# A change to a kernel

A Trainium2 kernel in raw Bass. Each change is traced through the code before it is run; then its result is given, and at the end why.

## The inputs

From the reference program:

~~~python
D_MODEL = 1024
BATCH = 1
SEQ = 512
DEPTH = 2
DEC_BATCH = 8
DEC_SEQ = 16
PAST_LEN = 512
CHUNK = 64
QBLOCK = 128
N_A = DEPTH // 2
N_B = DEPTH - N_A
H_A = 4
DK_A = D_MODEL // 2 // H_A
DV_A = D_MODEL // H_A
KD_A = H_A * DK_A
VD_A = H_A * DV_A
GATE_RANK = 16
GATE_TAU = 16.0
IN_A = 2 * KD_A + 2 * VD_A + GATE_RANK
H_B = 8
NOPE = 128
ROPE = 64
V_B = D_MODEL // H_B
VD_B = H_B * V_B
Q_LORA = 384
KV_LORA = 256
IN_B = Q_LORA + VD_B
ROPE_BASE = 10000.0
EPS = 1e-6
kernel_name = "yoco_gla_mla_streaming_step"
_drawn_inputs = setup_inputs
def setup_inputs(seed: int = 0) -> dict:
    key = jax.random.key(seed)
    ks = jax.random.split(key, 24)
    f32 = jnp.float32
    def w(k, shape, fan_in):
        return jax.random.normal(k, shape, f32) * (fan_in ** -0.5)
    def g(k, shape):
        return 1.0 + 0.05 * jax.random.normal(k, shape, f32)
    return {
        "x_prompt": jax.random.normal(ks[0], (BATCH, SEQ, D_MODEL), f32),
        "x_sample": jax.random.normal(ks[1], (DEC_BATCH, DEC_SEQ, D_MODEL), f32),
        "state_gla": jax.random.normal(ks[2], (N_A, DEC_BATCH, H_A, DK_A, DV_A), f32),
        "cache_ckv": jax.random.normal(ks[3], (DEC_BATCH, PAST_LEN, KV_LORA), f32),
        "cache_krope": jax.random.normal(ks[4], (DEC_BATCH, PAST_LEN, ROPE), f32),
        "a_norm_pre": g(ks[5], (N_A, D_MODEL)),
        "a_w_in": w(ks[6], (N_A, D_MODEL, IN_A), D_MODEL),
        "a_w_gate2": w(ks[7], (N_A, GATE_RANK, KD_A), GATE_RANK),
        "a_b_gate": 0.1 * jax.random.normal(ks[8], (N_A, KD_A), f32),
        "a_head_norm": g(ks[9], (N_A, VD_A)),
        "a_w_out": w(ks[10], (N_A, VD_A, D_MODEL), VD_A),
        "a_norm_post": g(ks[11], (N_A, D_MODEL)),
        "kv_norm": g(ks[12], (D_MODEL,)),
        "kv_w_down": w(ks[13], (D_MODEL, KV_LORA + ROPE), D_MODEL),
        "kv_latent_norm": g(ks[14], (KV_LORA,)),
        "kv_w_uk": w(ks[15], (KV_LORA, H_B * NOPE), KV_LORA),
        "kv_w_uv": w(ks[16], (KV_LORA, VD_B), KV_LORA),
        "b_norm_pre": g(ks[17], (N_B, D_MODEL)),
        "b_w_in": w(ks[18], (N_B, D_MODEL, IN_B), D_MODEL),
        "b_q_norm": g(ks[19], (N_B, Q_LORA)),
        "b_w_uq": w(ks[20], (N_B, Q_LORA, H_B * (NOPE + ROPE)), Q_LORA),
        "b_w_out": w(ks[21], (N_B, VD_B, D_MODEL), VD_B),
        "b_norm_post": g(ks[22], (N_B, D_MODEL)),
    }
def setup_inputs(seed=0):
    import zlib
    import numpy as np
    out = dict(_drawn_inputs(seed))
    spreads = {}
    factors = {}
    for name, (base, spread) in spreads.items():
        noise = np.random.default_rng([zlib.crc32(name.encode()), seed]).standard_normal(out[name].shape)
        drawn = base * np.exp(spread * noise) if base else spread * noise
        out[name] = __import__('jax').numpy.asarray(drawn.astype(out[name].dtype))
    for name, factor in factors.items():
        out[name] = (out[name] * factor).astype(out[name].dtype)
    return out
~~~

## The kernel

This version passes the check below. Parts that the changes do not touch are left out, as marked.

~~~python
import concourse.bass as bass
from concourse import mybir
from contextlib import ExitStack
P = 128
D = 1024
KD = D // P
SEQ = 512
SB, SL = 8, 16
PAST = 512
NP = SEQ // P
NT = NP + 1
TOK = NT * P
HALF = TOK // 2
HA, DK, DV = 4, 128, 256
RANK = 16
HB, NOPE, ROPE, VB = 8, 128, 64, 128
RH = ROPE // 2
QL, KL = 384, 256
KQ, KC = QL // P, KL // P
EPS = 1e-6
NEG = -float(2 ** 120)
# ... lines 22 to 27 stand in the diff
Z_ORDER = (0, HA, 2, 3, 1)
EARLY_GATE = 2
EARLY_TILES = 3
def columns(sizes):
    out, at = {}, 0
# ... lines 33 to 38 left out
def slabs():
# ... lines 40 to 56 left out
    gb = {("gb", s): halves("b_w_in", QL + s * 256, "b_norm_pre") for s in range(4)}
# ... lines 58 to 69 left out
SLABS = slabs()
# ... lines 71 to 74 left out
PITCH = {name: 2 * VG if name == "v0g" else PIECE for name in SLABS}
# ... lines 76 to 83 left out
def slabs_before():
    held, out = {}, {}
    for name in SLABS:
        out[name] = list(dict.fromkeys(held[at] for at in sorted(halves_of(name)) if at in held))
        held.update((at, name) for at in halves_of(name))
    return out
BEFORE = slabs_before()
def steps():
    out = []
    def load(name):
        out.extend(("piece", name, j) for j in range(len(SLABS[name])))
# ... lines 95 to 108 left out
    for h in range(HA):
        last = h + 1 == HA
        if h:
            out += [("e", h)] + [("qp", h)] * (h > 1) + [("q", h), ("k", h), ("qlo", h), ("klo", h)]
            load(("g", h))
            out += [("v", h), ("kT", h), ("vs", h)]
        out += [("sc", h)]
        if not h:
# ... lines 117 to 124 stand in the diff
            out += [("gl", t) for t in range(EARLY_GATE, NT - 1)] + [("oT", 0), ("gl", NT - 1)]
            out += [("oT", t) for t in range(1, NT)]
            load(("wo", "A", 1))
        else:
            load(("v", h + 1))
            out += [("o", h), ("lds", h + 1)]
    project_out(out, load, "A")
    latent_layer(out, load)
    project_out(out, load, "B")
    return out
def project_out(out, load, ph):
# ... lines 136 to 140 left out
    else:
        out += [("so",), ("soh",)]
        load(("wo", ph, 2))
        out += [("y", ph, 1), ("ys", ph, 0)]
        load(("wo", ph, 3))
        out += [("ys", ph, 1), ("y", ph, 2), ("ys", ph, 2), ("sum", ph)]
    if ph == "B":
        for t in range(NT):
            out += [("yt", ph, t), ("r", ph, t), ("oy", t)]
        return
# ... lines 151 to 160 stand in the diff
            out += [("lc", t - 4)]
def latent_layer(out, load):
    out += [("lcn",)]
    load("kq")
    out += [("qa",), ("qas",)]
    load(("gb", 3))
    out += [("kq",), ("kqs",), ("cn",), ("och",), ("qs",)]
    load(("gb", 2))
# ... lines 169 to 186 left out
def prompt_heads(out, load):
    for h in range(-1, HB):
        if h >= 0:
            out += [("T", h, 0), ("T", h, 1)]
        if h + 1 < HB:
            out += [("S", h + 1, 0), ("S", h + 1, 1), ("N", h + 1, 0), ("N", h + 1, 1)]
        else:
            out += [("ct", 2), ("cr", 2), ("cs", 0), ("ss", 1)]
# ... lines 195 to 214 stand in the diff
            out += [("cs", b + 1)]
        if b + 2 < SB:
            out += [("ss", b + 2)]
        if b > SB - 3:
            out += [("y0", b - SB + 2)]
# ... lines 220 to 231 stand in the diff
    "och": ("sp",), "y0": ("pe", "act", "dve"), "oy": ("sp",), "keep": ("sp",), "ldk": ("sp",), "yt": ("pe", "act", "dve"), "sum": ("pool",), "xk": ("act", "dve"), "xn": ("act",), "vx": ("pe",), "rq": ("pool",), "rr": ("pool",), "plo": ("dve",), "g0x": ("act", "dve"), "gw": ("act", "dve"),
    "gf": ("dve",), "gfh": ("act",), "vo": ("act",), "gfl": ("dve",), "vg": ("act", "dve"), "glT": ("pe", "act"), "g0": ("pe", "act", "dve"), "em": ("act",), "xT": ("pe", "act", "dve"),
    "z": ("pe", "dve", "act"), "ln": ("act",), "lg": ("dve",), "lgh": ("act", "dve"), "qp": ("pe",), "rs": ("act",), "c": ("pe", "act"), "e": ("act",),
# ... lines 235 to 245 stand in the diff
    "cr": ("sp", "act", "pool"), "ss": ("pe", "dve", "act"), "cs": ("sp", "act", "pool"),
# ... lines 247 to 252 stand in the diff
        return ("pe", "act")
    if step in APART:
        return ("sp", "act")
    if step[0] == "g0" and step[1] < EARLY_TILES:
        return ("pe",)
    if step[0] == "piece" and not any(w[5] for w in SLABS[step[1]][step[2]]):
        return ("sp", "act", "dve")
    return PARTS[step[0]]
# ... lines 261 to 284 stand in the diff
    at = {e: {} for e in ("pe", "act", "dve", "pool")}
    for s in STEPS:
        for e in at.keys() & set(parts(s)):
# ... lines 288 to 290 left out
def read_out(step):
    if step == ("qp", 1):
        return "act", *step
    if step[0] == "g0" and step[1] < EARLY_TILES:
        return "dve", "g0x", step[1]
    if step[0] in ("qp", "z"):
        return "dve", {"qp": "q", "z": "lg"}[step[0]], *step[1:]
    if step == ("c", 0):
        return "act", "e", 0
    return LAST_READER[step[0]], *step
# ... lines 301 to 308 stand in the diff
        one = s[0] in ONE_BANK
        if s in FIRST_BANKS:
            mine = list(FIRST_BANKS[s])
            numbers[s] = mine
            earlier[s] = list(dict.fromkeys(held[m] for m in mine if m in held))
            held.update((m, s) for m in mine)
            continue
        at += 0 if one else at % 2
        mine = [(at + i) % NBANK for i in range(1 if one else 2)]
        numbers[s], at = mine, at + len(mine)
        earlier[s] = list(dict.fromkeys(held[m] for m in mine if m in held))
        held.update((m, s) for m in mine)
# ... lines 321 to 343 left out
NSTAT = max(b for _, b in STAT.values())
# ... lines 345 to 347 left out
def program(nc, dram, outs):
    fp32, fp32r = mybir.dt.float32, mybir.dt.float32r
    ALU, ACT, AX = mybir.AluOpType, mybir.ActivationFunctionType, mybir.AxisListType
    MUL, ADD, SUB = ALU.mult, ALU.add, ALU.subtract
    (y_prompt, y_sample, st_prompt, st_sample, ckv_prompt, krope_prompt, ckv_sample, krope_sample) = outs
    kept = nc.dram_tensor("kept_rows", (P, NT, D), fp32, kind="Internal").ap()
    w_dram = {n: dram[n].rearrange("(k p) n -> p k n", p=P) for n in
              ("kv_w_down", "kv_w_uk", "kv_w_uv")}
    for n in ("a_w_in", "a_w_out", "b_w_in", "b_w_uq", "b_w_out"):
        w_dram[n] = dram[n][0].rearrange("(k p) n -> p k n", p=P)
    w_dram["w_ukT"] = dram["w_ukT"]
    w_dram["v0g"] = dram["v0g"]
    uq_rope = w_dram["b_w_uq"].rearrange("p k (h n) -> p k h n", n=NOPE + ROPE)
    ctx = ExitStack()
    with ctx:
        def sem(name):
            return ctx.enter_context(nc.semaphore(name))
        place = [-(-nc.sbuf_base // 64) * 64]
        def sb(name, shape, dt=fp32):
            size = 2 if dt == mybir.dt.bfloat16 else 4
            for n in shape[1:]:
                size *= n
            at = place[0]
            place[0] += -(-size // 32) * 32
            assert place[0] <= nc.sbuf_usable_end, (name, place[0], nc.sbuf_usable_end)
            return nc.alloc_sbuf_tensor_at(name, shape, dt, offset=at)
# ... lines 374 to 381 left out
        stage = [sb(f"stage{i}", [P, PIECE]) for i in range(NSTAGE)]
# ... lines 383 to 393 left out
        stat2 = sb("stat2", [P, NSTAT])
        junk = sb("junk", [P, D], mybir.dt.bfloat16)
        rows_at = place[0]
        rows = sb("rows", [P, NT, D])
        gate_at = place[0]
        gate3 = sb("gate3", [P, HA * DK], fp32r)
        place[0] = rows_at
        x_raw = sb("x_raw", [P, KD, TOK])
        place[0] = gate_at + 4 * HA * DK
# ... lines 403 to 408 left out
        Ep, Em = sb("Ep", [P, TOK]), sb("Em", [P, TOK])
# ... lines 410 to 412 left out
        qT, kT = pair("qT", [P, TOK]), pair("kT", [P, TOK])
# ... lines 414 to 416 left out
        scT_end, place[0] = place[0], kt_at
        kt = sb("kt", [P, TOK])
        place[0] = scT_end
        st_in = sb("st_in", [P, NP, DV])
        st = pair("st", [P, NP, DV])
        st_s = sb("st_s", [P, SB, DV])
# ... lines 423 to 428 left out
        place[0] = z_at
# ... lines 430 to 433 left out
        place[0] = z_at
        x_nat = sb("x_nat", [P, NT, D])
        assert place[0] <= lg_at
        place[0] = lg_at
# ... lines 438 to 440 left out
        place[0] = phase_at
        qS_at = place[0]
        x1 = sb("x1", [P, NT, D])
        qlT_at = place[0]
# ... lines 445 to 453 left out
        krn = sb("krn", [P, NT, ROPE])
        thb = sb("thb", [P, TOK])
        flat_rows = rows[:, :, :].rearrange("p t d -> p (t d)")
        qln = flat_rows[:, 0:NT * QL].rearrange("p (t n) -> p t n", n=QL)
        gateT = flat_rows.rearrange("p (h n) -> p h n", n=TOK)
        place[0] = rows_at
        oT_lo = sb("oT_lo", [P, HB, TOK], fp32r)
# ... lines 461 to 466 stand in the diff
        qS_s = sb("qS_s", [P, SB, HB, SL], fp32r)
        place[0] = qS_s_at
        oS_s = sb("oS_s", [P, HB, P], fp32r)
        place[0] = temp_at
        qrn, rtmp = [sb(f"qrn{i}", [P, HB * ROPE]) for i in range(2)], sb("rtmp", [P, HB * ROPE])
        place[0] = temp_at
# ... lines 473 to 475 left out
        place[0] = temp_at
        spT = pair("spT", [P, TOK])
        place[0] = prob_at
        sprob.append(sb("sprob1", [P, NT, P]))
        place[0] = gate_at
# ... lines 481 to 488 left out
        def put(at, name, shape, dt=fp32):
# ... lines 490 to 498 left out
        place[0] = lat_gain_at
        ctxn = sb("ctxn", [P, KL])
        place[0] = gate_at
        xB = sb("xB", [P, NT, D])
        assert place[0] <= block_at[3]
        place[0] = block_at[4]
# ... lines 505 to 528 left out
        def values_to(g, i, t):
            return vN[:, 4:HB, i, t, :] if g == 0 else vN[:, 0:4, i, t, :]
        def by_stream(x, h):
            return x.rearrange("p k b (h n) -> p k b h n", n=SL)[:, :, :, h, :]
        def S1(name, src=None, t=None):
            a, b = STAT[name]
            src = stat if src is None else src
            return src[:, a:b] if t is None else src[:, a + t:a + t + 1]
        done = {"pe": sem("tensor_done"), "act": sem("scalar_done"), "dve": sem("vector_done"), "pool": sem("gpsimd_done")}
# ... lines 538 to 544 stand in the diff
        def after(eng, who, *step):
            eng.wait_ge(done[who], AT[who][step])
# ... lines 547 to 550 left out
        def before_bank(eng, step):
            for old in BANK_BEFORE[step]:
                after(eng, *read_out(old))
            return banks(step)
        def weights(name):
            at = HALF_AT[name] * PIECE
            return [x[:, at:] for x in slab[SLAB_AT[name]]]
        def value(h):
            return vN[:, (h + 4) % HB, :, :, :]
        def spot(n, i):
            _kind, name, j = STAGED[n]
            _w, k0, k1, _c0, cols, _g = SLABS[name][j][i]
# ... lines 563 to 573 stand in the diff
        def used(name, j):
            return sum((w[2] - w[1]) * w[4] for w in SLABS[name][j])
        block = ctx.enter_context(nc.Block())
        @block.sync
# ... lines 578 to 585 stand in the diff
                    source = {"ct": "ckvT", "cr": "kropeT", "cs": "cache_ckv"}[step[0]]
# ... lines 587 to 596 stand in the diff
                    to = spot(n, i)
                    if w == "uq_rope":
# ... lines 599 to 607 stand in the diff
            sp.dma_start(gain["a_norm_pre"][:, :], dram["a_norm_pre"]).then_inc(first_gain_in, 16)
            load_stage(0)
# ... lines 610 to 613 left out
            for n in FIRST_WEIGHTS:
# ... lines 615 to 618 left out
            load_stage(NEXT_WEIGHTS)
# ... lines 620 to 624 left out
            for step in STEPS:
                if "sp" not in parts(step):
# ... lines 627 to 634 stand in the diff
                elif kind == "lds":
                    h = step[1]
                    if h == 0:
                        sp.dma_start(post[:, :], dram["a_norm_post"].to_broadcast([P, D])).then_inc(post_in, 16)
# ... lines 639 to 641 left out
                    else:
                        after(sp, "pe", "c", HA - 1)
# ... lines 644 to 657 stand in the diff
                elif kind == "keep":
                    t = step[1]
                    after(sp, "dve", "r", "A", t)
                    sp.dma_start(kept[:, t, :], x1[:, t, :]).then_inc(kept_out, 16)
                elif kind == "ldk":
                    after(sp, "pe", "sv", SB - 1)
                    sp.wait_ge(kept_out, 16 * NT)
                    sp.dma_start(xB[:, :, :], kept).then_inc(rest_in, 16)
                elif kind == "och":
# ... lines 667 to 669 left out
                    sp.dma_start(post[:, :], dram["b_norm_post"].to_broadcast([P, D])).then_inc(post_in, 16)
# ... lines 671 to 684 left out
        def _(pool):
            own = [0]
            def link(ins):
                own[0] += 1
                ins.then_inc(pool_own, 1)
                pool.wait_ge(pool_own, own[0])
# ... lines 691 to 698 left out
            link(pool.memset(minus_half[:, :], -0.5))
            link(pool.memset(raw(gl3[:, :, :]), 0.0))
            for c in (RANK, 32 + RANK):
                pool.memset(raw(gl3[:, :, c:c + 1]), 1.0).then_inc(ones_set, 1)
            for step in STEPS:
                if "pool" not in parts(step):
                    continue
                kind = step[0]
# ... lines 707 to 713 stand in the diff
                            last = pool.tensor_tensor(spot(n, i), spot(n, i), over(gain[g][:, k0:k1], cols), MUL)
                elif kind == "rq":
                    pool.wait_ge(done["act"], AT["act"][("xn", NT - 1)])
                    r = S1(("r",), stat2)
                    link(pool.tensor_scalar(r, S1(("x",)), 1.0 / D, EPS, MUL, ADD))
                    last = pool.tensor_tensor(r, r, minus_half[:, 0:NT], ALU.pow)
                elif kind == "rr":
                    r, rr = S1(("r",), stat2), S1(("rr",), stat2)
# ... lines 722 to 738 left out
                elif kind == "r":
                    _, ph, t = step
# ... lines 741 to 777 left out
        def _(act):
            def copy(out, in_):
                return act.activation(out, in_, ACT.Copy)
# ... lines 781 to 783 left out
            for step in STEPS:
                if "act" not in parts(step):
                    continue
                kind = step[0]
                who = parts(step)[parts(step).index("act") - 1] if parts(step)[0] != "act" else None
                if who and who != "sp":
                    after(act, who, *step)
                bank, row = banks(step) if step in BANK_NO else (None, None)
                if kind == "piece":
# ... lines 793 to 805 stand in the diff
                    last = act.activation(hat[0][:, k, :], x_raw[:, k, :], ACT.Copy, scale=gain["a_norm_pre"][:, k:k + 1])
# ... lines 807 to 810 left out
                elif kind == "gw":
                    act.wait_ge(gate_in, 16)
                    last = copy(gate3[:, :], gate_raw[:, :])
# ... lines 814 to 838 left out
                elif kind == "c":
                    h = step[1]
                    for a, (t, m) in enumerate(C_TILES):
                        v = bank[:, a, 0:m * (P + 2)].rearrange("p (t n) -> p t n", n=P + 2)
                        copy(cumT[:, h, t * P:(t + m) * P].rearrange("p (t n) -> p t n", n=P), v[:, :, 0:P])
                        last = act.activation(decay[:, h, t:t + m].unsqueeze(2), v[:, :, P:P + 1], ACT.Exp)
                elif kind == "e":
# ... lines 846 to 852 stand in the diff
                        for a, (t, m) in enumerate(C_TILES):
                            v = first_cum(a, m)
                            act.activation(Ep[:, t * P:(t + m) * P].rearrange("p (t n) -> p t n", n=P), v[:, :, 0:P], ACT.Exp)
# ... lines 856 to 896 left out
                elif kind == "gts":
                    after(act, "dve", "k", step[1])
                    last = act.activation(Em[:, 0:DV], bank[:, 0, 0:DV], ACT.Tanh, scale=S1(("rh",), stat2, NP))
                elif kind == "U":
                    last = copy(st[0][:, 1:, :], st_in[:, 1:, :])
                elif kind == "o":
                    for t in range(NP):
# ... lines 904 to 909 stand in the diff
                        last = act.activation(junk[:, i * 256:(i + 1) * 256], row[:, i * 256:(i + 1) * 256], ACT.Square, accum_out=S1(("y", ph, t), t=s))
                elif kind == "y0":
                    last = act.activation(junk[:, 0:256], bank[:, 0, 0:256], ACT.Square, accum_out=S1(("y", "B", step[1]), t=0))
                elif kind == "yt":
                    _, ph, t = step
                    last = act.activation(junk[:, 0:256], bank[:, 0, 0:256], ACT.Square, scale=D ** -0.5, accum_out=S1(("y", ph, t), t=3))
                elif kind == "rs":
# ... lines 917 to 942 left out
                elif kind == "gb":
                    _, s, j = step
# ... lines 945 to 955 left out
                elif kind == "vh":
                    _, g, t = step
                    last = act.activation(values_to(g, 0, t), bank[:, 0, :].rearrange("p (h n) -> p h n", n=VB), ACT.Copy, scale=0.5)
                elif kind == "qabs":
                    last = copy(by_stream(qab[0][:, :, :, :], step[1]), bank[:, 0, 0:KL].rearrange("p (k b n) -> p k b n", k=KC, n=SL))
                elif kind == "S":
                    _, h, u = step
                    for j, (i, c0) in enumerate(zip(UNITS[u], (0, UNITS[u][0] + 1))):
                        last = act.activation(prob[u][:, c0:c0 + i + 1, :], bank[:, j, 0:(i + 1) * P].rearrange("p (s n) -> p s n", n=P),
                                              ACT.Exp, bias=S1(("S", h, u), stat2, j), accum_out=S1(("S", h, u), t=j))
                elif kind == "T":
# ... lines 967 to 973 stand in the diff
                        after(act, "pe", "O", (1, 4)[b])
# ... lines 975 to 981 stand in the diff
                        after(act, "pe", "O", (2, 5)[b])
# ... lines 983 to 989 stand in the diff
                        after(act, "pe", "O", HB - 2 + b)
                        after(act, "pe", "S", HB - 1, 1)
                        after(act, "pe", "qabs", HB - 1)
                    last = copy(cn_hi[b % 2][:, :, :], staged_as(kind, step))
                elif kind == "ss":
# ... lines 995 to 1010 left out
        def _(dve):
            own = [0]
            def link(ins):
                own[0] += 1
                ins.then_inc(dve_own, 1)
                dve.wait_ge(dve_own, own[0])
            def tt(out, a, b, op):
                return dve.tensor_tensor(out, a, b, op)
            def low(lo, full, hi):
                return dve.tensor_tensor(lo, full, raw(hi), SUB)
# ... lines 1021 to 1036 left out
            for step in STEPS:
# ... lines 1038 to 1040 left out
                if parts(step)[0] != "dve":
                    after(dve, parts(step)[parts(step).index("dve") - 1], *step)
                bank, row = banks(step) if step in BANK_NO else (None, None)
                if kind in ("piece", "plo"):
                    _, name, j = step
                    after(dve, "act", "piece", name, j)
# ... lines 1047 to 1053 stand in the diff
                elif kind == "gw":
                    last = low(gate3[32:64, :], gate_raw[32:64, :], gate3[32:64, :])
# ... lines 1056 to 1069 left out
                    last = dve.scalar_tensor_tensor(rows[:, t, 0:DV], first_gate(t), 1.0, banks(("g0", t))[0][:, 0, 0:DV], ADD, MUL)
# ... lines 1071 to 1083 left out
                elif kind == "q":
# ... lines 1085 to 1097 left out
                    mine = q_own[:, :, :].rearrange("p (g e) n -> p g e n", e=2)
# ... lines 1099 to 1143 left out
                elif kind == "U":
                    if step[1]:
                        dve.wait_ge(final_out, 16 * step[1])
                    for t in range(NP):
# ... lines 1148 to 1153 left out
                        if t < NP - 1:
                            link(dve.tensor_scalar(st_in[:, nxt, :], u, e_end, decay[:, step[1], t + 1:t + 2], MUL, MUL))
                        else:
                            last = dve.tensor_scalar(st_in[:, 0, :], u, e_end, None, MUL)
                elif kind == "Slo":
                    after(dve, "act", "U", step[1])
                    last = low(st[1][:, 1:, :], st_in[:, 1:, :], st[0][:, 1:, :])
                elif kind == "Us":
# ... lines 1162 to 1171 stand in the diff
                        v = rows[:, t, h * DV:(h + 1) * DV]
                        o = row[:, i * DV:(i + 1) * DV]
                        last = (dve.scalar_tensor_tensor(v, o, S1(("o", h), stat2, t), v, MUL, MUL) if h + 1 < HA or t < EARLY_GATE
                                else dve.tensor_scalar(v, o, S1(("o", h), stat2, t), None, MUL))
# ... lines 1176 to 1181 stand in the diff
                    t = slice(0, NP) if kind == "y" else slice(NP, NT)
                    m = NP if kind == "y" else 1
                    y = rows if ph == "A" else y_rows
                    dve.wait_ge(post_in, 32 if ph == "A" else 48)
                    last = tt(y[:, t, s * 256:(s + 1) * 256], row[:, 0:m * 256].rearrange("p (t n) -> p t n", n=256),
                              times(post[:, s * 256:(s + 1) * 256], m), MUL)
                elif kind == "yt":
                    _, ph, t = step
# ... lines 1190 to 1192 left out
                elif kind == "r":
                    _, ph, t = step
# ... lines 1195 to 1200 left out
                    last = dve.tensor_scalar(rows[:, t, :], x1[:, t, :], S1(("x1", t), stat2), None, MUL)
# ... lines 1202 to 1217 left out
                elif kind in ("qa", "qas", "kq", "kqs"):
# ... lines 1219 to 1221 left out
                    if kind[0] == "q":
                        last = dve.tensor_copy(qln[:, t, 0:256], v)
                    else:
# ... lines 1225 to 1233 stand in the diff
                    last = low(qlT[1][:, :, c], bank[:, 0, 0:QL].rearrange("p (k n) -> p k n", n=P), qlT[0][:, :, c])
                elif kind == "gb":
                    _, s, j = step
                    last = dve.scalar_tensor_tensor(gateT[:, 2 * s + j, :].rearrange("p (a n) -> p a n", a=2),
                                                    thb[:, :].rearrange("p (a n) -> p a n", a=2),
                                                    1.0, bank[:, :, 0:HALF], ADD, MUL)
# ... lines 1240 to 1252 left out
                elif kind == "qn":
                    hi, lo = (x[:, :].rearrange("p (a n) -> p a n", a=2) for x in qN)
# ... lines 1255 to 1257 left out
                elif kind == "vh":
                    _, g, t = step
                    last = dve.scalar_tensor_tensor(values_to(g, 1, t), bank[:, 0, :].rearrange("p (h n) -> p h n", n=VB), 0.5, raw(values_to(g, 0, t)), MUL, SUB)
                elif kind == "qabs":
                    hi, lo = (by_stream(x[:, :, :, :], step[1]) for x in qab)
# ... lines 1263 to 1266 left out
                elif kind == "S":
                    _, h, u = step
# ... lines 1269 to 1272 left out
                elif kind == "N":
                    _, h, u = step
# ... lines 1275 to 1307 left out
        def _(pe):
# ... lines 1309 to 1335 left out
            for step in STEPS:
                if "pe" not in parts(step):
                    continue
                kind = step[0]
                bank, row = before_bank(pe, step) if step in BANK_NO else (None, None)
                if kind in ("xT", "oT"):
                    t = step[-1]
# ... lines 1343 to 1349 stand in the diff
                    k = step[1]
                    after(pe, "dve", "xk", k)
                    after(pe, "dve", "piece", "v0g", k // 2)
                    w = [x[:, k * VG:(k + 1) * VG] for x in weights("v0g")]
                    for t in range(NT):
                        last = mm3(banks(("vg", t // 2))[0][:, t % 2, 0:VG], cut(hat, A_, k, slice(t * P, (t + 1) * P)), w, k == 0, k == KD - 1)
# ... lines 1356 to 1414 left out
                elif kind == "Us":
                    _, h, j = step
# ... lines 1417 to 1444 left out
                elif kind in ("y", "ys"):
                    _, ph, s = step
# ... lines 1447 to 1451 left out
                elif kind == "yt":
                    _, ph, t = step
# ... lines 1454 to 1457 left out
                elif kind == "cT":
                    t = step[1]
                    after(pe, "dve", "kqs")
                    for c in range(KC):
                        pe.transpose(bank[:, 0, c * P:(c + 1) * P], ckvn[:, t, c * P:(c + 1) * P], ident)
                    last = pe.transpose(bank[0:ROPE, 1, 0:P], krn[:, t, :], ident)
                elif kind in ("qa", "qas"):
                    last = natural(row, "ql0", range(NP) if kind == "qa" else [NP], 256, KD, hat)
                elif kind in ("kq", "kqs"):
# ... lines 1467 to 1473 stand in the diff
                    _, s, j = step
                    ready(("gb", s))
                    w = [x[:, :].rearrange("p (k n) -> p k n", n=256) for x in weights(("gb", s))]
# ... lines 1477 to 1504 left out
                elif kind == "vh":
                    _, g, t = step
# ... lines 1507 to 1517 left out
                elif kind == "S":
                    _, h, u = step
# ... lines 1520 to 1529 left out
                elif kind == "T":
                    _, h, u = step
# ... lines 1532 to 1592 left out
    before = (i[:, None] <= i[None, :]).astype(np.float32)
# ... lines 1594 to 1604 left out
    row = (i == 0).astype(np.float32)[:, None]
# ... lines 1606 to 1610 left out
def kernel(**inputs):
# ... lines 1612 to 1624 left out
    at = 2 * HA * DK
# ... lines 1626 to 1629 left out
    for at in (0, 32):
# ... lines 1631 to 1635 left out
    for name, a in data.items():
        arrays[f"in_{name}_dram"] = a
        dram[name] = nc.dram_tensor(f"in_{name}_dram", a.shape, _mybir.dt.from_np(a.dtype), kind="ExternalInput").ap()
# ... lines 1639 to 1642 left out
~~~

## The check

Each version is built for the chip and then run in the instruction-level simulator with its race detector on. The run must end, and the outputs must be finite and agree with the reference within bounds. A version can fail by a data race, a semaphore race, a deadlock, NaN or inf, wrong values, a read of memory that it has not written, or a refusal by the build. The simulator fills memory that was never written with NaN and refuses most reads of bytes that still belong to an earlier tile.

## Change 1, to the kernel above

~~~diff
--- before.py
+++ after.py
@@ -22,6 +22,7 @@
 SCALE = (NOPE + ROPE) ** -0.5
 PIECE = 1024
 NSTAGE = 4
+NWIDE = 6
 NBANK = 8
 VG = DV + RANK
 WARM = 6
@@ -117,8 +118,9 @@
             out += [("vo",), ("U", h), ("sclo", h), ("Slo", h), ("stp", h), ("piece", ("qk", 1), 1), ("qp", 1)]
         else:
             out += [("sclo", h), ("U", h), ("Slo", h), ("stp", h)]
+            out += [("gl", t) for t in range(EARLY_GATE)] if last else []
             load(("wo", "A", 0) if last else ("qk", h + 1))
-            out += [("gl", t) for t in range(EARLY_GATE)] if last else [("gt", h), ("gts", h)]
+            out += [] if last else [("gt", h), ("gts", h)]
         out += [("os", h), ("Us", h, 0), ("Us", h, 1), ("sts", h)]
         if last:
             out += [("o", h), ("ldr",)]
@@ -151,10 +153,14 @@
     for t in range(NT + 4):
         if t < NT:
             out += [("yt", ph, t), ("r", ph, t), ("keep", t)]
-        if 0 <= t - 1 < NT:
-            out += [("rs", t - 1), ("rx", t - 1)]
+        if t == NT:
+            out += [("rs", NT - 1)]
         if 0 <= t - 3 < NT:
             out += [("xT", "B", t - 3)]
+        if 0 <= t - 1 < NT - 1:
+            out += [("rs", t - 1)]
+        if 0 <= t - 1 < NT:
+            out += [("rx", t - 1)]
         if t == NT + 1:
             load("ql0")
         if 0 <= t - 4 < NT:
@@ -195,20 +201,28 @@
         if h + 2 < HB:
             out += [("qn", h + 2), ("kh", h + 2)]
         if h == 6:
-            out += [("ss", 0), ("cr", 1)]
+            out += [("ss", 0)]
         if h >= 0:
             out += [("O", h), ("Oh", h)]
         if h + 2 < HB:
-            out += [("qabs", h + 2)]
+            out += [("qabs", h + 2)] if h != -1 else []
+        if h == 0:
+            out[out.index(("T", 0, 1)) + 1:out.index(("T", 0, 1)) + 1] = [("qabs", 1)]
         if 0 <= h < 4:
             load(("hd", h + 4))
         elif h == 4:
             out += [("ct", 0), ("cr", 0)]
         elif h == 5:
-            out += [("ct", 1)]
+            out += [("ct", 1), ("cr", 1)]
 def samples(out, load):
     for b in range(SB):
         out += [("st", b)]
+        if b in (2, 4):
+            out += [("piece", ("wo", "B", 0), b // 2 - 1)]
+        elif b in (5, 6):
+            out += [("piece", "uv", b - 5)]
+        elif b == 7:
+            load(("wo", "B", 1))
         if b + 3 < SB:
             out += [("ct", b + 3), ("cr", b + 3)]
         if b + 1 < SB:
@@ -220,12 +234,6 @@
         if b:
             out += [("cx", b - 1)]
         out += [("sv", b)]
-        if b in (2, 4):
-            out += [("piece", ("wo", "B", 0), b // 2 - 1)]
-        elif b in (5, 6):
-            out += [("piece", "uv", b - 5)]
-        elif b == 7:
-            load(("wo", "B", 1))
     out += [("ldk",), ("y0", 2), ("cx", SB - 1), ("y0", 3)]
 PARTS = {
     "const": ("sp", "pool"), "piece": ("sp", "pool", "act", "dve"), "lds": ("sp",), "sts": ("sp",), "stp": ("sp",), "ldr": ("sp",),
@@ -235,11 +243,11 @@
     "q": ("dve", "act"), "k": ("pe", "dve", "act"), "qlo": ("dve",), "klo": ("dve",),
     "v": ("pe", "act", "dve"), "vs": ("pe", "act", "dve"), "kT": ("pe", "act", "dve"), "sc": ("pe", "dve", "act"),
     "sclo": ("dve",), "gt": ("pe", "act", "dve"), "gts": ("pe", "act", "dve"), "U": ("pe", "dve", "act"),
-    "Slo": ("dve",), "os": ("pe", "act", "pool", "dve"), "o": ("pe", "act", "pool", "dve"), "Us": ("pe", "dve"),
+    "Slo": ("dve",), "os": ("pe", "act", "pool", "dve"), "o": ("pe", "act", "pool", "dve"), "Us": ("pe", "dve", "act"),
     "oT": ("pe", "act", "dve"), "y": ("pe", "act", "dve"), "ys": ("pe", "act", "dve"), "r": ("pool", "dve"),
     "rx": ("pool", "dve"), "lc": ("pe", "act", "dve"), "lcn": ("pool", "dve"), "gl": ("pe", "act", "dve"),
     "cn": ("act", "dve"), "cT": ("pe", "act", "dve"), "qa": ("pe", "act", "dve"), "qas": ("pe", "act", "dve"),
-    "kq": ("pe", "act", "dve"), "kqs": ("pe", "act", "dve"), "qs": ("pool", "dve"), "gb": ("pe", "act", "dve"),
+    "kq": ("pe", "act", "dve"), "kqs": ("pe", "act", "dve"), "qs": ("pool", "act"), "gb": ("pe", "act", "dve"),
     "qT": ("pe", "act", "dve"), "qr": ("pe", "dve"), "qrT": ("pe", "act", "dve"), "qn": ("pe", "act", "dve"),
     "N": ("dve",), "Oh": ("act", "dve"), "cx": ("pe", "act", "dve"), "soh": ("act", "dve"), "kh": ("pe", "act", "dve"), "vh": ("pe", "act", "dve"), "qabs": ("pe", "act", "dve"),
     "S": ("pe", "dve", "act"), "T": ("pe", "act", "dve"), "O": ("pe", "dve"), "ct": ("sp", "act", "dve"),
@@ -247,6 +255,8 @@
     "st": ("pe", "act", "dve"), "sv": ("pe", "dve"), "so": ("pe", "dve"),
 }
 def parts(step):
+    if step == ("rx", NT - 1):
+        return ("pool", "act")
     if step == ("c", 0):
         return ("pe",)
     if step == ("qp", 1):
@@ -261,24 +271,46 @@
 LAST_READER = {k: [e for e in p if e in ("act", "dve")][-1] for k, p in PARTS.items() if "pe" in p and len(p) > 1}
 LAST_READER.update({k: "dve" for k in ("k", "sc", "U")})
 LAST_READER["S"] = LAST_READER["ss"] = "act"
-LAST_READER["vg"] = "dve"
+LAST_READER["vg"] = LAST_READER["Us"] = "dve"
 STEPS = steps()
 assert len(set(STEPS)) == len(STEPS)
 STAGED = [s for s in STEPS if s[0] in ("piece", "ct", "cr", "cs")]
 STAGED_NO = {s: n for n, s in enumerate(STAGED)}
+FIRST_WIDE, LAST_WIDE = STAGED_NO["ct", 2], STAGED_NO["cs", SB - 1]
+def share_stages():
+    at, held, mine, old = 0, {}, [], []
+    for n in range(len(STAGED)):
+        ring = NWIDE if FIRST_WIDE <= n <= LAST_WIDE else NSTAGE
+        at = min(range(ring), key=lambda i: held.get(i, -1))
+        mine.append(at)
+        old.append(held.get(at))
+        held[at] = n
+    return mine, old
+STAGE_OF, STAGE_OLD = share_stages()
+def next_loads():
+    out, at = {}, -1
+    for n in range(len(STAGED)):
+        if n < NSTAGE or n in FIRST_WEIGHTS or n == NEXT_WEIGHTS:
+            continue
+        old = STAGE_OLD[n] if STAGE_OLD[n] is not None else FIRST_WIDE - 2
+        at = max(at, old)
+        out.setdefault(at, []).append(n)
+    return {n: out.get(n, []) for n in range(len(STAGED))}
+STAGE_NEXT = {}
 APART = [("piece", ("qk", 0), j) for j in range(2)]
 def low_step(step):
     return ("plo", *step[1:]) if step in APART else step
 FIRST_WEIGHTS = [STAGED_NO["piece", ("g", 0), j] for j in range(2)]
 NEXT_WEIGHTS = STAGED_NO["piece", ("qk", 0), 0]
+STAGE_NEXT.update(next_loads())
 assert [s[1:] for s in STAGED if s[0] == "piece"] == [(name, j) for name, pieces in SLABS.items() for j in range(len(pieces))]
 def stage_counts():
-    count, out = [0] * NSTAGE, []
+    count, out = [0] * NWIDE, []
     for n, step in enumerate(STAGED):
         windows = SLABS[step[1]][step[2]] if step[0] == "piece" else [("cache", 0, 1)]
         for w, k0, k1, *_ in windows:
-            count[n % NSTAGE] += 16 * (k1 - k0 if w == "uq_rope" else 1)
-        out.append(count[n % NSTAGE])
+            count[STAGE_OF[n]] += 16 * (k1 - k0 if w == "uq_rope" else 1)
+        out.append(count[STAGE_OF[n]])
     return out
 STAGE_COUNT = stage_counts()
 def count_parts():
@@ -301,8 +333,8 @@
 BANKED = [("vg", i) for i in range(3)] + [s for s in STEPS if "pe" in PARTS[s[0]] and s[0] != "vx"]
 ONE_BANK = ("z", "g0", "gl", "vs", "gts", "lc", "qT", "kh", "vh", "qabs", "O", "sv", "cx", "y0", "ys", "yt", "qas", "kqs", "os", "qr")
 FIRST_BANKS = {("vg", 0): (0, 1), ("vg", 1): (2, 3), ("vg", 2): (4,), ("g0", 0): (5,), ("g0", 1): (6,), ("g0", 2): (7,), ("glT",): (0, 1),
-               ("z", 0): (0,), ("z", HA): (1,), ("z", 2): (2,), ("z", 3): (3,), ("z", 1): (6,), ("qp", 0): (4, 5), ("g0", 3): (7,), ("g0", 4): (6,),
-               ("c", 0): (0, 1), ("k", 0): (2, 3), ("c", 1): (6, 7), ("c", 2): (0, 1), ("kT", 0): (4, 5), ("c", 3): (2, 3)}
+               ("z", 0): (0,), ("z", HA): (1,), ("z", 2): (2,), ("z", 3): (3,), ("z", 1): (6,), ("qp", 0): (4, 5), ("g0", 3): (7,), ("g0", 4): (0,),
+               ("c", 0): (2, 3), ("k", 0): (6, 7), ("c", 1): (0, 1), ("c", 2): (2, 3), ("kT", 0): (4, 5), ("c", 3): (6, 7)}
 def bank_numbers():
     at, held, numbers, earlier = FIRST_BANKS["c", 3][-1] + 1, {}, {}, {}
     for s in BANKED:
@@ -461,6 +493,9 @@
         place[0] = qlT_at
         y_rows = sb("y_rows", [P, NT, D])
         sprob = [sb("sprob0", [P, NT, P])]
+        for i in range(NSTAGE, NWIDE):
+            place[0] = qlT_at + 4 * D * (i - NSTAGE + 2)
+            stage.append(sb(f"stage{i}", [P, PIECE]))
         place[0] = qS_at
         qS = sb("qS", [P, HB, SEQ], fp32r)
         qS_s_at = place[0]
@@ -538,7 +573,7 @@
         act_own, dve_own, pool_own = sem("scalar_own"), sem("vector_own"), sem("gpsimd_own")
         consts_in, const_r_in, x_in, gains_in = sem("consts_in"), sem("const_r_in"), [sem(f"x{k}_in") for k in range(KD)], sem("gains_in")
         first_gain_in, x_nat_in = sem("first_gain_in"), [sem(f"x_nat{t}_in") for t in range(NT)]
-        stage_in = [sem(f"stage{i}_in") for i in range(NSTAGE)]
+        stage_in = [sem(f"stage{i}_in") for i in range(NWIDE)]
         state_in, state_out, final_out, rest_in, post_in = sem("state_in"), sem("state_out"), sem("final_out"), sem("rest_in"), sem("post_in")
         latent_out, y_out, kept_out = sem("latent_out"), sem("y_out"), sem("kept_out")
         ones_set, own_set, gate_in = sem("ones_set"), sem("own_set"), sem("gate_in")
@@ -563,11 +598,11 @@
             if name == "kq":
                 wide = sum(w[4] for w in SLABS[name][j])
                 at = sum(w[4] for w in SLABS[name][j][:i])
-                return stage[n % NSTAGE][:, 0:(k1 - k0) * wide].rearrange("p (k n) -> p k n", n=wide)[:, :, at:at + cols]
+                return stage[STAGE_OF[n]][:, 0:(k1 - k0) * wide].rearrange("p (k n) -> p k n", n=wide)[:, :, at:at + cols]
             at = sum((w[2] - w[1]) * w[4] for w in SLABS[name][j][:i])
-            return stage[n % NSTAGE][:, at:at + (k1 - k0) * cols].rearrange("p (k n) -> p k n", n=cols)
+            return stage[STAGE_OF[n]][:, at:at + (k1 - k0) * cols].rearrange("p (k n) -> p k n", n=cols)
         def staged_as(kind, step):
-            x = stage[STAGED_NO[step] % NSTAGE]
+            x = stage[STAGE_OF[STAGED_NO[step]]]
             if kind == "cr":
                 return x[:, 0:PAST]
             return x[:, :].rearrange("p (k n) -> p k n", n=PAST if kind == "ct" else KL)
@@ -578,8 +613,11 @@
         def _(sp):
             def load_stage(n):
                 step = STAGED[n]
-                if n >= NSTAGE:
-                    old = STAGED[n - NSTAGE]
+                if STAGE_OLD[n] is None and n >= NSTAGE:
+                    after(sp, "pe", "kh", HB - 1)
+                    after(sp, "pe", "vh", 1, NP - 1)
+                elif STAGE_OLD[n] is not None:
+                    old = STAGED[STAGE_OLD[n]]
                     after(sp, parts(old)[-1] if old not in APART else "dve", *low_step(old))
                 if step[0] != "piece":
                     b, m = step[1], PAST if step[0] == "cr" else KC * PAST
@@ -587,10 +625,10 @@
                     from_ = dram[source][b]
                     if step[0] == "ct":
                         from_ = from_.rearrange("p k n -> p (k n)")
-                    to = stage[n % NSTAGE][:, 0:m]
+                    to = stage[STAGE_OF[n]][:, 0:m]
                     if step[0] == "cs":
                         from_, to = from_.rearrange("(s p) n -> p s n", p=P), to.rearrange("p (s n) -> p s n", n=KL)
-                    sp.dma_start(to, from_).then_inc(stage_in[n % NSTAGE], 16)
+                    sp.dma_start(to, from_).then_inc(stage_in[STAGE_OF[n]], 16)
                     return
                 _kind, name, j = step
                 for i, (w, k0, k1, c0, cols, _g) in enumerate(SLABS[name][j]):
@@ -599,9 +637,9 @@
                         h0 = c0 // ROPE
                         for k in range(k0, k1):
                             sp.dma_start(to[:, k, :].rearrange("p (h n) -> p h n", n=ROPE),
-                                         uq_rope[:, k, h0:h0 + 4, NOPE:NOPE + ROPE]).then_inc(stage_in[n % NSTAGE], 16)
+                                         uq_rope[:, k, h0:h0 + 4, NOPE:NOPE + ROPE]).then_inc(stage_in[STAGE_OF[n]], 16)
                     else:
-                        sp.dma_start(to, w_dram[w][:, k0:k1, c0:c0 + cols]).then_inc(stage_in[n % NSTAGE], 16)
+                        sp.dma_start(to, w_dram[w][:, k0:k1, c0:c0 + cols]).then_inc(stage_in[STAGE_OF[n]], 16)
             def load_x(k):
                 sp.dma_start(x_raw[:, k, :], dram["xT"][:, k, :]).then_inc(x_in[k], 16)
             load_x(0)
@@ -627,8 +665,7 @@
                     continue
                 kind = step[0]
                 if step in STAGED_NO:
-                    n = STAGED_NO[step] + NSTAGE
-                    if n < len(STAGED) and n not in FIRST_WEIGHTS and n != NEXT_WEIGHTS:
+                    for n in STAGE_NEXT[STAGED_NO[step]]:
                         load_stage(n)
                 elif kind == "const":
                     sp.dma_start(const_raw[:, :], dram["const_r"]).then_inc(const_r_in, 16)
@@ -644,14 +681,14 @@
                     sp.dma_start(st_s[:, :, :], dram["state_gla"][0, :, h].rearrange("b k v -> k b v")).then_inc(state_in, 16)
                 elif kind == "sts":
                     h = step[1]
-                    after(sp, "dve", "Us", h, 1)
+                    after(sp, "act", "Us", h, 1)
                     sp.dma_start(st_sample[0, :, h].rearrange("b k v -> k b v"), st_s[:, :, :]).then_inc(state_out, 16)
                 elif kind == "stp":
                     h = step[1]
                     after(sp, "dve", "U", h)
                     sp.dma_start(st_prompt[0, 0, h], st_in[:, 0, :]).then_inc(final_out, 16)
                 elif kind == "ldr":
-                    for who, s in (("dve", ("Us", HA - 1, 1)), ("act", ("o", HA - 1)), ("pe", ("Us", HA - 1, 1))):
+                    for who, s in (("act", ("Us", HA - 1, 1)), ("act", ("o", HA - 1)), ("pe", ("Us", HA - 1, 1))):
                         after(sp, who, *s)
                     sp.dma_start(x1[:, 0:NP, :], dram["x_prompt"][0].rearrange("(t p) d -> p t d", p=P)).then_inc(rest_in, 16)
                     sp.dma_start(x1[:, NP, :], dram["x_sample"].rearrange("b l d -> (b l) d")).then_inc(rest_in, 16)
@@ -707,7 +744,7 @@
                 if kind == "piece":
                     _, name, j = step
                     n = STAGED_NO[step]
-                    pool.wait_ge(stage_in[n % NSTAGE], STAGE_COUNT[n])
+                    pool.wait_ge(stage_in[STAGE_OF[n]], STAGE_COUNT[n])
                     pool.wait_ge(gains_in, 16 * (len(gain) - 1))
                     for i, (w, k0, k1, c0, cols, g) in enumerate(SLABS[name][j]):
                         if g:
@@ -793,13 +830,13 @@
                     _, name, j = step
                     n = STAGED_NO[step]
                     if who == "sp":
-                        act.wait_ge(stage_in[n % NSTAGE], STAGE_COUNT[n])
+                        act.wait_ge(stage_in[STAGE_OF[n]], STAGE_COUNT[n])
                     if name == ("wo", "B", 1):
                         after(act, "pe", "ss", SB - 1)
                     for b in BEFORE[name]:
                         after(act, "pe", *USERS[b])
                     m = used(name, j)
-                    last = copy(weights(name)[0][:, j * PITCH[name]:j * PITCH[name] + m], stage[n % NSTAGE][:, 0:m])
+                    last = copy(weights(name)[0][:, j * PITCH[name]:j * PITCH[name] + m], stage[STAGE_OF[n]][:, 0:m])
                 elif kind == "xk":
                     k = step[1]
                     act.wait_ge(x_in[k], 16)
@@ -846,7 +883,6 @@
                     h = step[1]
                     if h:
                         after(act, "dve", "k", h - 1)
-                        after(act, "dve", "Us", h - 1, 1)
                         act.activation(Ep[:, :], cumT[:, h, :], ACT.Exp)
                         last = act.activation(Em[:, :], cumT[:, h, :], ACT.Exp, scale=-1.0)
                     else:
@@ -904,6 +940,16 @@
                         last = act.activation(junk[:, t * DV:(t + 1) * DV], row[:, t * DV:(t + 1) * DV], ACT.Square, accum_out=S1(("o", step[1]), t=t))
                 elif kind == "os":
                     last = act.activation(junk[:, 0:DV], row[:, 0:DV], ACT.Square, accum_out=S1(("o", step[1]), t=NP))
+                elif kind == "Us":
+                    _, h, j = step
+                    for b in range(4 * j, 4 * j + 4):
+                        last = act.activation(st_s[:, b, :], st_s[:, b, :], ACT.Copy, scale=Ep[:, SEQ + b * SL + SL - 1:SEQ + (b + 1) * SL])
+                elif kind == "qs":
+                    for t in range(NT):
+                        last = act.activation(qln[:, t, :], qln[:, t, :], ACT.Copy, scale=S1(("qa",), stat2, t))
+                elif kind == "rx":
+                    t = step[1]
+                    last = act.activation(rows[:, t, :], x1[:, t, :], ACT.Copy, scale=S1(("x1", t), stat2))
                 elif kind in ("y", "ys"):
                     _, ph, s = step
                     for i, t in enumerate(range(NP) if kind == "y" else [NP]):
@@ -967,7 +1013,7 @@
                     last = copy(pT[step[2]][0][:, :], row[:, 0:TOK])
                 elif kind == "ct":
                     b, n = step[1], STAGED_NO[step]
-                    act.wait_ge(stage_in[n % NSTAGE], STAGE_COUNT[n])
+                    act.wait_ge(stage_in[STAGE_OF[n]], STAGE_COUNT[n])
                     if b > 1:
                         after(act, "pe", "ss", b - 2)
                     else:
@@ -975,7 +1021,7 @@
                     last = copy(sT_hi[b % 2][:, :, :], staged_as(kind, step))
                 elif kind == "cr":
                     b, n = step[1], STAGED_NO[step]
-                    act.wait_ge(stage_in[n % NSTAGE], STAGE_COUNT[n])
+                    act.wait_ge(stage_in[STAGE_OF[n]], STAGE_COUNT[n])
                     if b > 1:
                         after(act, "pe", "ss", b - 2)
                     else:
@@ -983,7 +1029,7 @@
                     last = copy(skS[b % 2][:, :], staged_as(kind, step))
                 elif kind == "cs":
                     b, n = step[1], STAGED_NO[step]
-                    act.wait_ge(stage_in[n % NSTAGE], STAGE_COUNT[n])
+                    act.wait_ge(stage_in[STAGE_OF[n]], STAGE_COUNT[n])
                     if b > 1:
                         after(act, "pe", "sv", b - 2)
                     else:
@@ -1047,7 +1093,7 @@
                     m = used(name, j)
                     hi, lo = weights(name)
                     c = slice(j * PITCH[name], j * PITCH[name] + m)
-                    last = low(lo[:, c], stage[STAGED_NO["piece", name, j] % NSTAGE][:, 0:m], hi[:, c])
+                    last = low(lo[:, c], stage[STAGE_OF[STAGED_NO["piece", name, j]]][:, 0:m], hi[:, c])
                 elif kind == "xk":
                     k = step[1]
                     last = dve.scalar_tensor_tensor(hat[1][:, k, :], x_raw[:, k, :], gain["a_norm_pre"][:, k:k + 1], raw(hat[0][:, k, :]), MUL, SUB)
@@ -1162,10 +1208,7 @@
                     _, h, j = step
                     dve.wait_ge(state_in, 16 * (h + 1))
                     v = st_s[:, 4 * j:4 * j + 4, :]
-                    link(tt(v, row.rearrange("p (b n) -> p b n", n=DV), v, ADD))
-                    for b in range(4 * j, 4 * j + 4):
-                        e = Ep[:, SEQ + b * SL + SL - 1:SEQ + (b + 1) * SL]
-                        last = dve.tensor_scalar(st_s[:, b, :], st_s[:, b, :], e, None, MUL)
+                    last = tt(v, row.rearrange("p (b n) -> p b n", n=DV), v, ADD)
                 elif kind in ("o", "os"):
                     h = step[1]
                     for i, t in enumerate(range(NP) if kind == "o" else [NP]):
@@ -1176,6 +1219,8 @@
                 elif kind == "y0":
                     t = step[1]
                     dve.wait_ge(post_in, 48)
+                    if t > 1:
+                        after(dve, "pool", "cs", SB - 1)
                     last = tt(y_rows[:, t, 0:256], bank[:, 0, 0:256], post[:, 0:256], MUL)
                 elif kind in ("y", "ys"):
                     _, ph, s = step
@@ -1225,9 +1270,6 @@
                         link(rotate(krn[:, t, :], v[:, :, 0:ROPE],
                                     [cst(c).rearrange("p (t n) -> p t n", n=RH)[:, t, :] for c in ("cos", "sin")], thb))
                         last = dve.tensor_copy(qln[:, t, 256:QL], v[:, :, ROPE:ROPE + QL - 256])
-                elif kind == "qs":
-                    for t in range(NT):
-                        last = dve.tensor_scalar(qln[:, t, :], qln[:, t, :], S1(("qa",), stat2, t), None, MUL)
                 elif kind == "qT":
                     t = step[1]
                     c = slice(t * P, (t + 1) * P)
@@ -1343,7 +1385,7 @@
                     if kind == "oT":
                         after(pe, "dve", *(("gl", t) if t >= EARLY_GATE else ("o", HA - 1)))
                     else:
-                        after(pe, "dve", "rx", t)
+                        after(pe, parts(("rx", t))[-1], "rx", t)
                     for k in range(KD):
                         last = pe.transpose(row[:, k * P:(k + 1) * P], rows[:, t, k * P:(k + 1) * P], ident)
                 elif kind == "vx":
@@ -1467,7 +1509,7 @@
                     last = natural(row, "kq", [NP] if kind == "kqs" else range(NP), ROPE + QL - 256, KD, hat)
                 elif kind == "qT":
                     t = step[1]
-                    after(pe, "dve", "qs")
+                    after(pe, "act", "qs")
                     for k in range(KQ):
                         last = pe.transpose(bank[:, 0, k * P:(k + 1) * P], qln[:, t, k * P:(k + 1) * P], ident)
                 elif kind == "gb":
~~~

### Trace

1. The hunks, in order.
 - `NWIDE = 6`: stage count.
 - `("gl", t)` moves ahead of `load(("wo","A",0))`.
 - `rs`/`rx`/`xT` are reordered in `project_out` for phase A.
 - `("cr", 1)` moves to h = 5, and `("qabs", 1)` moves behind `("T", 0, 1)`.
 - Pieces in `samples` move to just behind `("st", b)`.
 - `Us` gains "act", `qs` moves from DVE to ACT, and `("rx", 4)` moves to ACT.
 - `LAST_READER["Us"]` is pinned to "dve".
 - `share_stages`, `next_loads` and `stage_counts` replace `n % NSTAGE`.
 - `FIRST_BANKS` changes for `g0 4`, `c 0..3` and `k 0`.
 - `stage4` and `stage5` are laid over `y_rows`, with six `stage_in` semaphores.
 - `sts` and `ldr` wait on ACT; `e` loses its `Us` wait; `y0` gains a wait; PE waits for `qs` and `rx` are renamed.

2. Stage ring, first trips. `min(..., held.get(i, -1))` gives slots 0,1,2,3,0,..., the same as n % 4, with `STAGE_OLD` n-4. `next_loads` then places n at step n-4, as the removed `STAGED_NO[step] + NSTAGE` did, with the same exclusions. This stretch is unchanged.

3. Stage ring, middle. Let F = `STAGED_NO["ct", 2]`. The entries before it are ct0 (F-4), cr0, ct1 (F-2) and cr1 (F-1). F takes slot 4 and F+1 (cr2) takes slot 5, both with old None. F+2 = cs0 replaces ct0, F+3 = ct3 replaces cr0, F+4 = cr3 replaces ct1, and F+5 = cs1 replaces cr1. In `next_loads`, F through F+4 are issued at step ct1 and F+5 at step cr1. Does SP block on something that it must itself feed? At ct1 it waits on `kh 7` and `vh 1`; `kh 7` is emitted at h = 5 before ct1. It then waits for ct0, cr0 and ct1, whose loads went out at earlier entries. cr1 was issued at F-5. ACT's ct1 waits on O 4 and cr1 on O 5, and both precede them in `STEPS`. No cycle closes.

4. Stage ring, last. After cs7 the ring is 4 slots. `at = max(at, old)` is monotone, so loads leave in index order and each waits for the old step's last part. Each slot has its own semaphore, and `stage_counts` adds by `STAGE_OF`, so thresholds agree with DMAs per slot. A load starts only after the previous contents were consumed, whose consumer waited for that slot's full count, so increments from two loads cannot mix. The Trainium skill asks for one semaphore per in-flight slot, which this keeps.

5. Memory of the new slots. `stage4` lies at qlT_at + 8192 and `stage5` at qlT_at + 12288, 4096 bytes each: `y_rows` tiles 2 and 3. `sprob0` comes after `y_rows`, at qlT_at + 20480, so it does not meet them. Earlier tenants are cleared by the waits on the last `kh` and `vh`; the last `kh` follows the last `qn` on the PE queue. Matmuls complete in program order by the skill's TensorE page. Lines 445-453, the full tenant list, are left out.

6. Does `y0` write tiles 2 or 3 while a slot is still read? `y0 0` and `y0 1` touch tiles 0 and 1. `y0 2` waits for pool `cs 7`, the last wide entry; earlier pool readers precede it on that queue. DVE's own reads in ct and piece waited for ACT and are earlier steps of its own, and DVE waits on its own `done` count after each step. Closed.

7. `Us`. DVE now only adds, and ACT waits `after(act, "dve", "Us", h, j)` before `act.activation(st_s..., scale=Ep...)`. The pointer scalar is a [P,1] SBUF operand, legal on ACT. `sts` waits on ACT `Us h 1`, and the next `lds` still follows the store. PSUM is read only by DVE, matching the pinned `LAST_READER`. Does `e` now overwrite `Ep`/`Em` too early? ACT passes its own `Us h-1 1`, which waited for DVE `Us h-1 1`, before reaching `e h`. All DVE readers up to there are therefore done, and the scaling reads of `Ep` are an earlier step of ACT's own, which waits on its own `done` count after each step. The removed line is replaced by this.

8. `rx 4`. ACT reads `x1[:, 4, :]` after the pool wait; `rs 4` stands earlier on the ACT queue and reads the same rows. `keep` only reads `x1`. PE takes `parts(("rx", t))[-1]`, which is "act" for t = 4. At t = 5 the order is rs 4, xT 2, rx 4; xT 4 comes at t = 7. Order holds.

9. `qs`. ACT reads `qln`, whose writers are DVE in `qa`, `qas`, `kq` and `kqs`: `dve.tensor_copy(qln[:, t, 256:QL], ...)`. Formerly the same engine scaled it. ACT's printed wait is the generic one on pool `qs`. Does that imply DVE `kqs` is done? The pool body for `qs` and the ACT body of `cn` are in left-out lines, and either could carry the order. The printed lines neither show a wait on DVE nor exclude it. This remains the weak point. After it, `qT` waits on act `qs`, which is right.

10. Banks. `bank_numbers` derives `earlier` from the new table, so waits follow. c 0 at (2,3) waits for lg 2 and lg 3; k 0 at (6,7) for lg 1 and g0 3; c 1 at (0,1) for g0 4 or its predecessor and lg HA; c 2 at (2,3) for `e 0`; c 3 at (6,7) for k 0's DVE reader. After c 3, `at` = 8 maps to bank 0 by the modulo. A cycle would close if lg 2 or lg 3, or a step it waits for, sat behind a step that waits for c 0; the order of those steps is left out, and nothing printed shows it.

11. `qabs 1` goes after T(0,1) and before qn 2, so on PE it reads head 1 before the next `qn` is computed; hd 1's slab is reloaded only at h = 1. Moving the first `gl` steps ahead of the `wo A 0` load puts their ACT and DVE parts before that load's. The sample pieces keep their order, so the assertion on `SLABS` order holds; `wo B 1` still has its wait on `ss 7`, emitted at b = 5.

12. Weighing: stage ring, `Us` and `rx` close on printed lines. The riskiest new access is ACT's read of `qln` in `qs`, ordered by the printed `after(act, who, *step)` on pool, with its link to DVE resting on omitted lines; a data race there is the leading alternative, and a bank-order deadlock follows. No printed line establishes a fault, so the forecast is that the version passes, with moderate confidence.

Verdict before the run: it passes the check (chance of passing: 64 in 100).

### Result

The version failed with a data race.

~~~text
RaceCondition: Single-core race (core 0)
READ(rows_70) without proper synchronization with prior op WRITE(rows_70) which is DVE instruction #252, but this READ is only synchronized with DVE instructions through #251.
Prior Instruction I-2907 : DVE TensorCopy wait:S[scalar_done]>=173 out=[dt.float32@rows_70_set:[[5120, 128], [384, 4], [1, 256]]] in=[dt.float32@bank3_set:[[1024, 128], [1, 1024]]]  update:S[vector_done]++1
Current Instruction I-1524 : ACT Activation wait:S[gpsimd_done]>=40 out=[dt.float32@rows_70_set:[[5120, 128], [1, 384]]] in=[dt.float32@rows_70_set:[[5120, 128], [1, 384]], 0, dt.float32@stat2_68_set+110:[[160, 128], [1, 1]], 0] func=ActivationFunctionType.Copy 
~~~

## Trying a fix

Step 9 found it. I-1524, ACT's first `qs` scaling, waits only `gpsimd_done>=40`; I-2907 is DVE #252, `qa`'s copy into `qln[:, t, 0:256]`, and ACT is ordered only through #251. A wait on DVE `kqs` supplies the lost order, for `kq` and `kqs` too.

~~~diff
--- before.py
+++ after.py
@@ -946,4 +946,5 @@
                         last = act.activation(st_s[:, b, :], st_s[:, b, :], ACT.Copy, scale=Ep[:, SEQ + b * SL + SL - 1:SEQ + (b + 1) * SL])
                 elif kind == "qs":
+                    after(act, "dve", "kqs")
                     for t in range(NT):
                         last = act.activation(qln[:, t, :], qln[:, t, :], ACT.Copy, scale=S1(("qa",), stat2, t))
~~~

DVE passes `qa`, `qas`, `kq` and `kqs` in queue order, so its count at `kqs` covers every write into `qln`. That step precedes `qs` in `STEPS` and needs only earlier ACT work, so no cycle appears, and no count or space changes. The risk is a second fault that the stopped run hid: the omitted tenants under `stage4` and `stage5`, or an omitted DVE wait before `gateT` overwrites `qln`. Passing is still the likelier outcome. Chance of passing: 77 in 100.

The patched version passed the check.

The pass confirms the missing ACT-after-DVE order and that the extra wait closes no cycle. It cures the fault and keeps `qs` on ACT. The first four scalings, `t` 0 to 3, now also wait for `kqs`, which writes only tile 4; when all ran on DVE they stood behind it in its queue. The forecast's worries about `stage4`, `stage5` and `gateT` rested on left-out lines. The patched version was not run on a chip.

## Why change 1 failed

The deciding rule is the race check's, and the Trainium skill's architecture page agrees: engines run in parallel and only semaphores order them. Before the change, writer and scaler were both on DVE, in one queue, with `cn`'s DVE step between `kqs` and `qs` in `STEPS`. On a chip ACT could scale stale columns, or DVE could overwrite scaled ones, depending on timing; not run.

The trace in hindsight. Step 9 reached the right read. It noted that the printed wait is the pool one, then let it go because "either could carry the order", meaning the left-out pool `qs` and ACT `cn` bodies. Step 12 turned that into a pass.

The printed diff weighed the other way. `qs` had its consumer on DVE, so the old pool step likely needed to order only the statistics. The change adds no DVE wait to ACT's `qs`, yet renames PE's wait to `after(pe, "act", "qs")`. The writers' parts, `"qa": ("pe", "act", "dve")` and the same for `qas`, `kq` and `kqs`, put ACT before DVE, so ACT's own passage through those steps does not by itself imply DVE's copy. `Us` shows the contrast: there DVE directly precedes ACT in the tuple, so the generic wait covers it.

The bank-order deadlock raised in step 10 did not occur: the patched version keeps that table and passes.

To carry over. When a step moves to another engine, list every earlier writer of its operands, and every earlier reader of the bytes it overwrites, on the old engine, and find what orders the new engine after each, be it a direct wait, a later count of the same queue or a chain of waits through another engine; a generic wait on the step's preceding engine covers only what that engine itself did or waited for.
